# A change to a kernel

A Trainium2 kernel in raw Bass. Each change is traced through the code before it is run; then its result is given, and at the end why.

## The inputs

From the reference program:

~~~python
D_MODEL = 1024
BATCH = 1
SEQ = 512
DEPTH = 2
DEC_BATCH = 1
DEC_SEQ = 64
PAST_LEN = 512
CHUNK = 64
N_A_LAYERS = DEPTH // 2
N_B_LAYERS = DEPTH - N_A_LAYERS
M_HEADS = 8
M_DV = D_MODEL // M_HEADS
M_DK = M_DV // 2
M_IN = 2 * M_HEADS * M_DK + 2 * D_MODEL + 2 * M_HEADS
A_HEADS = 8
A_DH = D_MODEL // (2 * A_HEADS)
N_BUCKETS = 32
MAX_DISTANCE = 128
Q_BLOCK = 128
D_FF = -(-8 * D_MODEL // (3 * 256)) * 256
EPS = 1e-6
NEG_BIG = -1e30
kernel_name = 'yoco_mlstm_diffattn_stream_step'
_drawn_inputs = setup_inputs
def setup_inputs(seed: int = 0) -> dict:
    key = jax.random.key(seed)
    ks = jax.random.split(key, 40)
    def nrm(k, shape, scale):
        return jax.random.normal(k, shape, jnp.float32) * scale
    def gain(k, shape):
        return 1.0 + nrm(k, shape, 0.02)
    fan = D_MODEL ** -0.5
    b_in = nrm(ks[12], (N_A_LAYERS, M_HEADS), 0.1)
    b_f = jnp.linspace(3.0, 6.0, M_HEADS, dtype=jnp.float32)[None, :] + nrm(ks[13], (N_A_LAYERS, M_HEADS), 0.1)
    return {
        'x_prompt': nrm(ks[0], (BATCH, SEQ, D_MODEL), 1.0),
        'x_sample': nrm(ks[1], (DEC_BATCH, DEC_SEQ, D_MODEL), 1.0),
        'c_prompt': nrm(ks[2], (BATCH, D_MODEL), 1.0),
        'c_sample': nrm(ks[3], (DEC_BATCH, D_MODEL), 1.0),
        'state_mlstm_C': nrm(ks[4], (N_A_LAYERS, DEC_BATCH, M_HEADS, M_DK, M_DV), 0.1),
        'state_mlstm_n': nrm(ks[5], (N_A_LAYERS, DEC_BATCH, M_HEADS, M_DK), 0.1),
        'state_mlstm_m': jax.random.uniform(ks[6], (N_A_LAYERS, DEC_BATCH, M_HEADS), jnp.float32, 0.0, 2.0),
        'cache_k': nrm(ks[7], (DEC_BATCH, PAST_LEN, A_HEADS, 2, A_DH), 1.0),
        'cache_v': nrm(ks[8], (DEC_BATCH, PAST_LEN, A_HEADS, 2 * A_DH), 1.0),
        'ada_w': nrm(ks[9], (DEPTH, D_MODEL, 6 * D_MODEL), 0.5 * fan),
        'ada_b': nrm(ks[10], (DEPTH, 6 * D_MODEL), 0.02),
        'norm_g': gain(ks[11], (DEPTH, 2, D_MODEL)),
        'mlstm_w_in': nrm(ks[14], (N_A_LAYERS, D_MODEL, M_IN), fan),
        'mlstm_b_gates': jnp.concatenate([b_in, b_f], axis=-1),
        'mlstm_head_g': gain(ks[15], (N_A_LAYERS, M_HEADS, M_DV)),
        'mlstm_w_out': nrm(ks[16], (N_A_LAYERS, D_MODEL, D_MODEL), fan),
        'kv_norm_g': gain(ks[17], (D_MODEL,)),
        'w_k': nrm(ks[18], (D_MODEL, D_MODEL), fan),
        'w_v': nrm(ks[19], (D_MODEL, D_MODEL), fan),
        'k_norm_g': gain(ks[20], (A_DH,)),
        'attn_w_q': nrm(ks[21], (N_B_LAYERS, D_MODEL, D_MODEL), fan),
        'q_norm_g': gain(ks[22], (N_B_LAYERS, A_DH)),
        'attn_lambda': nrm(ks[23], (N_B_LAYERS, 4, A_DH), 0.1),
        'attn_head_g': gain(ks[24], (N_B_LAYERS, 2 * A_DH)),
        'attn_w_o': nrm(ks[25], (N_B_LAYERS, D_MODEL, D_MODEL), fan),
        'rel_bias': nrm(ks[26], (N_BUCKETS, A_HEADS), 0.5),
        'ffn_w_gate': nrm(ks[27], (DEPTH, D_MODEL, D_FF), fan),
        'ffn_w_up': nrm(ks[28], (DEPTH, D_MODEL, D_FF), fan),
        'ffn_w_down': nrm(ks[29], (DEPTH, D_FF, D_MODEL), D_FF ** -0.5),
    }
def setup_inputs(seed=0):
    import zlib
    import numpy as np
    out = dict(_drawn_inputs(seed))
    spreads = {}
    factors = {'mlstm_head_g': 8.0,
     'kv_norm_g': 2.85,
     'k_norm_g': 2.943,
     'q_norm_g': 8.0,
     'attn_head_g': 99.202,
     'cache_v': 35.438}
    for name, (base, spread) in spreads.items():
        noise = np.random.default_rng([zlib.crc32(name.encode()), seed]).standard_normal(out[name].shape)
        drawn = base * np.exp(spread * noise) if base else spread * noise
        out[name] = __import__('jax').numpy.asarray(drawn.astype(out[name].dtype))
    for name, factor in factors.items():
        out[name] = (out[name] * factor).astype(out[name].dtype)
    return out
~~~

## The kernel

This version passes the check below. Parts that the changes do not touch are left out, as marked.

~~~python
import math
from contextlib import ExitStack
import numpy as np
import concourse.bass as bass
from concourse import mybir
F32 = mybir.dt.float32
F32R = mybir.dt.float32r
ALU = mybir.AluOpType
ACT = mybir.ActivationFunctionType
AX = mybir.AxisListType
P = 128
D = 1024
KT = D // P
TP, TS = 512, 64
T = TP + TS
HT = T // 2
PH = TP - HT
TW = T + 2
TT = 5
H = 8
DK = 64
# ... lines 22 to 64 left out
        self.eng, self.sem, self.n, self.turns = eng, sem, 0, 0
# ... lines 66 to 68 left out
    def wait(self, but=0):
        self.eng.wait_ge(self.sem, self.turns + (self.n - but))
def loop(eng, count, body, steps=None, per_turn=0):
# ... lines 72 to 81 left out
        steps.n, steps.turns = start + per_turn * count, 0
def build(nc, x_in, cond, consts, small, oh_line, table, w_stream, w_down, ada_w, c0n_in, kcache, vcache,
          line_dram, y_out, cp_out, cs_out, m_out, k_out, vp_out, vs_out):
    with ExitStack() as ctx:
        sem = lambda name: ctx.enter_context(nc.semaphore(name))
        psum = ctx.enter_context(nc.psum_tensor("psum", [P, 8, 512], F32))
        base = -(-nc.sbuf_base // 32) * 32
        top = [base]
        def at(name, shape, offset, dt=F32):
# ... lines 91 to 132 left out
        qk = at("qk", [P, 8, T], off)
        kw = at("kw", [P, TT, H, DK], off + 8 * T * 4)
        vm = at("vm", [P, TT, H, 130], off + (8 * T + TT * H * DK) * 4)
        assert (8 * T + TT * H * (DK + 130)) * 4 <= 2 * FH * T * 4
        long_rows = at("long_rows", [H, 4, T], buf_at[1])
        qw = at("qw", [P, 4, TW], buf_at[1] + 4 * TW * 4)
        dec = at("dec", [P, H, TW], buf_at[1] + half_act)
# ... lines 140 to 161 left out
        bias_s = at("bias_s", [P, 2, T], qn_off + 12 * T)
        bias_p = [at(f"bias_p{s}", [P, 512], off) for s, off in enumerate((ring_at, o1))]
        kc_sb = [at(f"kc_sb{s}", [P, PAST], off + 2048) for s, off in enumerate((ring_at, o1))]
        vc_sb = [at(f"vc_sb{s}", [P, 4, P], off + 4096) for s, off in enumerate((ring_at, o1))]
        sc = at("sc", [P, 3, 1024], o1 + 6144)
        atr = at("atr", [P, 2, 512], o1 + 18432)
        selr = at("selr", [P, 2, DK], o1 + 22528)
        q_sb = at("q_sb", [P, 2, T], o1 + 23040)
        zq, yq, tq = (at(f"q_norm{n}", [P, T], o1 + 23040 + (8 + 4 * n) * T) for n in range(3))
        spare = o1 + 2 * half_act - TW * 4
        spare_at = spare // 32 * 32
        skip = (spare - spare_at) // 4
        assert spare_at >= o1 + 23040 + 20 * T
        o_late = [at(f"o_late{h}", [P, T], key_at[h]) for h in range(4, H)]
        o_place = [at("o_early", [P, T], key_at[0])] * 2 + [at("o_third", [P, T], key_at[2]), o_late[0]] + o_late
        early_hi = [at("early_hi0", [P, skip + T], spare_at, F32R)[:, skip:skip + T]]
        early_hi += [at(f"early_hi{h}", [P, T], values_at + (h - 1) * T * 4, F32R) for h in range(1, 4)]
        early_lo = [at(f"early_lo{h}", [P, T], key_at[n], F32R) for h, n in enumerate((1, 3, 0, 2))]
        ident = cst[:, C_ID:C_ID + P]
        one_col = cst[:, C_ONE:C_ONE + 1]
        cs_in = tmp[:, 5, 0:2 * KT].rearrange("p (k g) -> p k g", g=2)
        cs_tiles = [cst[:, C_HEAD:C_HEAD + P].rearrange("p (k c) -> p k c", c=32),
                    cst[:, C_MEAN + 32:C_MEAN + P].rearrange("p (k c) -> p k c", c=32),
                    cs_last[:, :].unsqueeze(1)]
        cs_col = lambda k: cs_tiles[0][:, k, :] if k < 4 else cs_tiles[1][:, k - 4, :] if k < 7 else cs_last[:, :]
        mean_sq = cst[:, C_MEAN:C_MEAN + 1].broadcast_to([P, P])
        LAMC, VEC = tiny[:, 0:1], tiny[:, 1:2]
        halves = lambda bank, lo=0, n=HT: psum[:, bank:bank + 2, lo:lo + n]
        as2 = lambda ap: ap.rearrange("p (a b) -> p a b", a=2)
        def head_part(part, h, c0=0, c1=T):
            return (early_hi, early_lo)[part][h][:, c0:c1] if h < 4 else act[BUF[A_O]][part][:, h, c0:c1]
        cond_ready, params_ready, line_in = sem("cond_ready"), sem("params_ready"), sem("line_in")
        x_in_sem = [sem(f"x_in{c}") for c in range(4)]
        mod_first = sem("mod_first")
        line_stored, line_done, line_mm = sem("line_stored"), sem("line_done"), sem("line_mm")
        line_back, line_spread = sem("line_back"), sem("line_spread")
        ada_first_in = [sem(f"ada_first_in{g}") for g in range(ADA_START // 2)]
# ... lines 199 to 204 stand in the diff
        unit_done = sem("unit_done")
        evac = [sem(f"evac{s}") for s in range(2)]
        v_tail, v_tail_lo, samples_ready = sem("v_tail"), sem("v_tail_lo"), sem("samples_ready")
        sq_ready, acc_done, ms_ready, ms_read, y0_ready, rstd_ready = (
            sem(n) for n in ("sq_ready", "acc_done", "ms_ready", "ms_read", "y0_ready", "rstd_ready"))
        hi_ready = [sem(f"hi_ready{a}") for a in range(7)]
        lo_ready = [sem(f"lo_ready{a}") for a in range(7)]
        waited = sem("waited")
        dve_step, act_step, pool_step = sem("dve_step"), sem("act_step"), sem("pool_step")
        sg_ready, hf_ready, hhi_ready, hid_ready = (
            sem(n) for n in ("sg_ready", "hf_ready", "hhi_ready", "hid_ready"))
        absf_ready, log_ready, rows_ready, floor_ready, c0n_loaded, m_stored = (
            sem(n) for n in ("absf_ready", "log_ready", "rows_ready", "floor_ready", "c0n_loaded", "m_stored"))
        c_zero = sem("c_zero")
        rows_stored, dec_masked, dec_ready, qw_ready = (
            sem(n) for n in ("rows_stored", "dec_masked", "dec_ready", "qw_ready"))
        rows_in = [sem(f"rows_in{g}") for g in range(2)]
        vones, acol_mm, wnew_ready, ktr_ready, kw_ready = (
            sem(n) for n in ("vones", "acol_mm", "wnew_ready", "ktr_ready", "kw_ready"))
        s_ready, p_ready, state_mm, state_out, state_stored = (
            sem(n) for n in ("s_ready", "p_ready", "state_mm", "state_out", "state_stored"))
        den_read, ssq_ready, z_ready, fy_ready, f_ready, hn_act, hn_dve, turned, vn_ready = (
            sem(n) for n in ("den_read", "ssq_ready", "z_ready", "fy_ready", "f_ready", "hn_act", "hn_dve", "turned", "vn_ready"))
        ksq_ready, kms_ready, ky_ready, kz_ready, k_ready = (
            sem(n) for n in ("ksq_ready", "kms_ready", "ky_ready", "kz_ready", "k_ready"))
        rcol_ready, kv_stored, mask_ready = sem("rcol_ready"), sem("kv_stored"), sem("mask_ready")
        lam_dot, lam_exp, xr_ready = sem("lam_dot"), sem("lam_exp"), sem("xr_ready")
        q_half_mm, q_half_read = sem("q_half_mm"), sem("q_half_read")
        diag_ready, wexp_ready, pv_done = sem("diag_ready"), sem("wexp_ready"), sem("pv_done")
        stream_in = [sem(f"stream_in{s}") for s in range(2)]
        sc_mm, scored, exped, weighted, at_mm, at_ready, av_done = (
            sem(n) for n in ("sc_mm", "scored", "exped", "weighted", "at_mm", "at_ready", "av_done"))
        o_out, osq_ready, oms_ready, oz_ready, oy_ready, ov_ready = (
            sem(n) for n in ("o_out", "osq_ready", "oms_ready", "oz_ready", "oy_ready", "ov_ready"))
        o_half_mm, o_half_read, o_done, o_x = sem("o_half_mm"), sem("o_half_read"), sem("o_done"), sem("o_x")
        y_stored = sem("y_stored")
        first_gate = sem("first_gate")
# ... lines 242 to 245 left out
            if name in SUM_NO:
                return w_sum4[:, :, :] if name == "S4" else w_sum[:, SUM_NO[name] - 1]
            tiles = raw[:, (d + int(name[1]) - 1) % 2, :].rearrange("p (k c) -> p k c", c=P)
            return tiles[:, int(name[2]) - 1:2 * MK:2, :]
        def product_used(eng, hf, g):
            n, j = divmod(g, 7)
            if j < 6:
                eng.wait_ge(ring_used, 24 * hf + 6 * n + j + 1)
            else:
                eng.wait_ge(unit_done, U_FFN1 + hf * FFN_HALF + 2 * FH + 2 * n + 2)
        def ring_free(eng, hf, g):
            if g >= 4:
                product_used(eng, hf, g - 4)
            else:
                eng.wait_ge(unit_done, U_FFN1 + hf * FFN_HALF + 2 * FH - (g < 2))
        R_IG, R_F, R_T, R_B, R_A, R_MU, R_NEG, R_W = range(8)
        R_FLOOR = R_T
        short_rows = tmp[0:H, 0:4, :]
        row = lambda r, c0=0, c1=T: (short_rows if r < R_A else long_rows)[:, r % 4, c0:c1]
        acol = tiny[:, 8:48].rearrange("p (t h) -> p t h", h=H)
        wnew = tiny[:, 48:88].rearrange("p (t h) -> p t h", h=H)
        ssq, den5, z5, y5, t5, f5 = (tiny[:, c:c + TT] for c in (88, 93, 98, 103, 108, 113))
        floor = tmp[:, 3, 128:168].rearrange("p (t h) -> p t h", h=H)
        keep = tmp[:, 3, 168:184].rearrange("p (a j) -> p a j", j=4)
        ends = tmp[0:H, 4, 0:40].rearrange("p (t h) -> p t h", h=H)
        wend = tmp[0:H, 4, 40:44]
        tmp_at = c0n_at - 6 * T * 4
        samples = [at(f"samples{n}", [P, KT, P], off, F32R) for n, off in enumerate((tmp_at + (4 * T + 64) * 4, c0n_at))]
        cp_sb = [at("cp_sb", [P, 2, 129], tail_at[3]), tmp[:, 3, 184:442].rearrange("p (q e) -> p q e", q=2)]
        pbuf, sg = tmp[:, 0:2, :], tmp[:, 4:6, :]
        hn = [tmp[:, 2, j * P:(j + 1) * P] for j in range(4)] + [tmp[0:TS, 3, 0:P]]
        hv = rstd
        rcol = tiny[:, 120:125]
        zcol, ycol, tcol = tiny[:, 125:130], tiny[:, 130:135], tiny[:, 135:140]
        mx, nmx, den, rec = (tiny[:, c:c + 6].rearrange("p (g c) -> p g c", c=2) for c in (140, 146, 152, 158))
        lam4 = tiny[:, 164:168]
        EPSC = tiny[:, 170:171]
# ... lines 283 to 289 stand in the diff
        by_unit = lambda ap: ap.rearrange("p (u c) -> p u c", c=32)
        block = ctx.enter_context(nc.Block())
        def wait_evac(eng, u0, i=0):
            if u0 // 2 > 0:
                eng.wait_ge(evac[u0 % 2], i + u0 // 2)
        def separate(eng):
            eng.sem_inc(waited, 1)
        @block.sync
        def _(sp):
            def load_unit(u0, i=0):
                src, blocks = (w_down, FH) if is_down(u0) else (w_stream, KT)
                if u0 >= 2:
                    sp.wait_ge(lo_split, i * 2 + (u0 - 1))
                sp.dma_start(raw[:, u0 % 2, 0:blocks * P], src[i * 2 + stream_index(u0)]).then_inc(raw_in[u0 % 2], 16)
            def load_ada(n0, i=0):
                p = (n0 - ADA_START) // 2
                if p >= 1:
                    sp.wait_ge(ada_mv, i + p)
                sp.dma_start(ada_ring[:, n0 % 2].rearrange("p k c -> p (k c)"), ada_w[i * 2 + n0]).then_inc(ada_in[n0 % 2], 16)
            def load_quad(q, parts):
                if q == 0:
                    sp.wait_ge(unit_done, U_OUT + 8)
                else:
                    sp.wait_ge(quad_mv, q)
                for j in parts:
                    sp.dma_start(ada_quad[:, j].rearrange("p k c -> p (k c)"), ada_w[ADA_QUADS + 4 * q + j]).then_inc(quad_in, 16)
            def load_pairs(u0, pairs, ada0=None):
                def pair(i):
                    for j in range(2):
                        load_unit(u0 + j, i)
                        if ada0 is not None:
                            load_ada(ada0 + j, i)
                loop(sp, pairs, pair)
            sp.dma_start(cs_in, cond).then_inc(cond_ready, 16)
            sp.dma_start(oh_sb[:, :], oh_line).then_inc(line_in, 16)
            sp.dma_start(tab_sb[:, :], table).then_inc(line_in, 16)
            for c in range(4):
# ... lines 327 to 343 left out
            for a in range(2):
                if a == 0:
                    sp.wait_ge(c_zero, 1)
                sp.dma_start(c0n[a * DK:(a + 1) * DK, :, a, :], c0n_in[:, a::2, :]).then_inc(c0n_loaded, 16)
# ... lines 348 to 350 left out
            def load_rows(h):
                if h == 0:
                    sp.wait_ge(rows_stored, 32)
                    sp.wait_ge(line_stored, 16)
                    sp.dma_start(m_out, row(R_MU, TP - 1)).then_inc(m_stored, 16)
                a, p = h % 2, h // 2
                sp.dma_start(dec[:, h, 0:T], line_dram[h, 1:2, 0:T].broadcast_to([P, T])).then_inc(rows_in[h // 4], 16)
                sp.dma_start(qw[a * DK:(a + 1) * DK, p, P:T], line_dram[h, 2:3, P:T].broadcast_to([DK, T - P])).then_inc(rows_in[h // 4], 16)
# ... lines 359 to 543 left out
        def _(pe):
            mm = pe.matmul
            def project(u0, i, parts, nk=KT, shift=0, ready=None, bank=None, k0=0, k1=None, weights=None, free=None):
# ... lines 547 to 555 left out
                for k in range(k0, nk if k1 is None else k1):
                    if ready:
                        pe.wait_ge(ready[0], ready[1] + k)
                    for n, (wp, ap) in enumerate(SPLIT3):
                        for half in range(2):
                            n_cols = HT + 2 * (half and shift)
                            last = mm(psum[:, b + half, 0:n_cols], weights[wp][:, k, :],
# ... lines 563 to 566 left out
            def matvec(rows, w, done):
                for k in range(KT):
                    for j in range(4):
                        r = slice(32 * j, 32 * j + 32)
                        last = mm(by_unit(rows[r]), cs_col(k), w(k)[:, :, r], start=(k == 0), stop=(k == KT - 1))
                last.then_inc(done, 1)
            def modulate(p):
                for half in range(2):
                    pe.wait_ge(ada_in[half], 16 * (p + 1))
                matvec(pair_rows(p), lambda k: ada_ring[:, :, k, :], ada_mv)
# ... lines 577 to 580 left out
            def project_values(u0, a, tails, ada0=None, between=None, free=None, banks=(range(TT), range(TT))):
                parts, pairs = act[BUF[a]], samples[tails // 2]
                for nh in range(2):
                    for kp in range(4):
# ... lines 585 to 587 left out
                        for kk in range(2):
                            k = 2 * kp + kk
                            for tt in range(TT):
# ... lines 591 to 602 left out
                                for n, (wp, ap) in enumerate(products):
                                    w = w_parts[s][wp][:, 4 * kk:4 * kk + 4].rearrange("p k c -> p (k c)")
                                    tokens = pairs[:, k, :] if ap == 2 else parts[ap][:, k, t0:t0 + P]
                                    last = mm(psum[:, banks[nh][tt], :], tokens, w,
                                              start=(k == 0 and n == 0), stop=(k == KT - 1 and n == len(products) - 1))
                        last.then_inc(unit_done, 1)
                        if ada0 is not None and kp % 2 == 1:
                            modulate(ada0 + 2 * nh + kp // 2)
                        if between is not None:
                            between(4 * nh + kp)
            def norm_sums(n):
                pe.wait_ge(acc_done, 8 * n + 8)
                for half in range(2):
                    last = mm(psum[:, 6 + half, 0:HT], mean_sq,
# ... lines 617 to 619 left out
            for half in range(2):
                n = LINE // 2
                mm(psum[0:H, 2 + half, 0:n], tab_sb[:, :], oh_sb[:, half * n:(half + 1) * n],
# ... lines 623 to 644 left out
            pe.wait_ge(mod_first, KT)
            project(U_Q + 1, 0, act[0], weights=w_q1)
            modulate(0)
            for p in range(1, 4):
                project(U_Q + 2 * p, 0, act[0])
                project(U_Q + 2 * p + 1, 0, act[0])
                modulate(p)
            def columns():
                pe.wait_ge(floor_ready, 1)
                for r, c in ((R_A, 0), (R_FLOOR, 40)):
                    for tt in range(TT):
                        n = P if tt < 4 else TS
                        pe.transpose(psum[0:n, 6, c + 8 * tt:c + 8 * tt + 8], row(r, tt * P, tt * P + n), ident[0:H, 0:H])
                pe.wait_ge(diag_ready, 1)
                mm(psum[:, 6, 80:120], one_col[0:H].broadcast_to([H, P]), ends, start=True, stop=True)
                for h in range(H):
                    o, c = DK * (h % 2), 120 + 4 * (h // 2)
                    last = mm(psum[o:o + DK, 6, c:c + 4], ident[0:H, h:h + 1].broadcast_to([H, DK]), wend, start=True, stop=True)
                last.then_inc(acol_mm, 1)
            def turn_keys(tt):
                if tt >= TT:
                    return
                n = P if tt < 4 else TS
                if tt == 0:
                    pe.wait_ge(wexp_ready, 1)
                    pe.wait_ge(evac[0], 5)
                    pe.wait_ge(evac[1], 4)
                else:
                    pe.wait_ge(kw_ready, tt)
                for f in range(4):
                    last = pe.transpose(psum[0:n, 6, f * P:(f + 1) * P], qk[:, 4 + f, tt * P:tt * P + n], ident)
                last.then_inc(ktr_ready, 1)
            columns()
            project_values(U_V, A_IN, 0, ada0=4, between=turn_keys)
            pe.wait_ge(v_tail, 2)
            pe.wait_ge(vones, 1)
            pe.wait_ge(kw_ready, TT)
# ... lines 682 to 694 stand in the diff
                    pe.wait_ge(state_out, p)
                for j in range(TT):
                    n = P if j < 4 else TS
                    b, c = (3, TS + 129 * j) if j < 3 else (4, P + 129 * (j - 3))
                    for a in range(2):
                        last = mm(psum[a * DK:(a + 1) * DK, b, c:c + 129], kw[0:n, j, 2 * p + a, :], vm[0:n, j, 2 * p + a, 0:129],
                                  start=True, stop=True)
                last.then_inc(state_mm, 1)
            def core_values(h):
                a, p = h % 2, h // 2
                pe.wait_ge(p_ready, h + 1)
                pe.wait_ge(state_out, p + 1)
                pe.wait_ge(qw_ready, p + 1)
# ... lines 708 to 713 stand in the diff
                        mm(out_tile(j), qw[:, p, j * P:j * P + n], c_sb[j - 1][:, a, :] if j < 4 else c0n[:, p, a, :], start=True, stop=False)
                    last = mm(out_tile(j), pbuf[:, h % 2, j * P:j * P + n], vm[:, j, h, 0:129], start=(j == 0), stop=True)
                last.then_inc(pv_done, 1)
            def core_turn(h):
                pe.wait_ge(hn_act, h + 1)
                pe.wait_ge(hn_dve, h + 1)
                for j in range(4):
                    pe.transpose(psum[:, 6, j * P:(j + 1) * P], hn[j], ident)
                pe.transpose(psum[:, 7, 0:TS], hn[4], ident[0:TS, 0:TS]).then_inc(turned, 1)
# ... lines 723 to 729 stand in the diff
                if h >= 1:
                    core_turn(h - 1)
                project(U_O + h, 0, act[0], bank=0, k0=6)
                if h % 2 == 0:
# ... lines 734 to 741 stand in the diff
            project(U_OUT, 0, act[1], ready=(lo_ready[A_HN], 1), k0=5, k1=KT - 1)
            project(U_OUT + 1, 0, act[1], k1=2)
            project(U_OUT, 0, act[1], ready=(lo_ready[A_HN], 1), k0=KT - 1)
            project(U_OUT + 1, 0, act[1], k0=2)
            pe.wait_ge(mod_ready, 2)
            modulate(12)
            for p in range(1, 4):
                project(U_OUT + 2 * p, 0, act[1])
                project(U_OUT + 2 * p + 1, 0, act[1])
                modulate(12 + p)
            def mixed(j, ap, k):
                even, odd = 2 * k, 2 * k + 1
                return (hid[ap][:, even, 0:HT],
                        hid[ap][:, odd, 0:HT],
                        hid[0][:, even, HT:T] if ap else mix_hi[:, 2, k],
                        hid[1][:, even, HT:T] if ap else mix_hi[:, 3, k],
                        (mix_lo if ap else mix_hi)[:, 0, k],
                        (mix_lo if ap else mix_hi)[:, 1, k],
                        hid[ap][:, odd, HT:T])[j]
            def out_pair(hf, n):
                d, tiles = U_FFN1 + hf * FFN_HALF + 2 * FH + 2 * n, FH * (2 + hf)
                b0, b1, b2 = ((4, 5, 6), (7, 0, 1))[n % 2]
                read = 32 * hf + 8 * n
                def product(j, bank, stop=True):
                    g = 7 * n + j
                    pe.wait_ge(ring_lo, 28 * hf + g + 1)
                    for k in range(MK):
                        for i, (wp, ap) in enumerate(SPLIT3):
                            last = mm(psum[:, bank, 0:HT], w_ring[:, (g + 2) % 4, wp, k, :], mixed(j, ap, k),
                                      start=(k == 0 and i == 0), stop=(stop and k == MK - 1 and i == 2))
                    return last
                def last_tile(j, half, bank, start=False):
                    for i, (wp, ap) in enumerate(SPLIT3):
                        last = mm(psum[:, bank, 0:HT], w_last[j][:, wp, :], hid[ap][:, 2 * MK, half * HT:(half + 1) * HT],
                                  start=(start and i == 0), stop=(i == 2))
                    return last
                if n >= 2:
# ... lines 779 to 854 left out
            def head_sums(c0, i=0):
# ... lines 856 to 861 left out
                for half in range(2):
                    last = mm(psum[:, 6 + half, 0:HT], cst[:, C_BLK:C_BLK + P], ksq[:, half * HT:(half + 1) * HT],
                              start=True, stop=True)
                last.then_inc(kms_ready, 1)
            def att_scores(g):
# ... lines 867 to 877 left out
                if qt < 4:
                    nk = (qt + 1) * P
                    for c in range(2):
                        r = slice(DK * c, DK * c + DK)
                        last = mm(psum[:, b + c, 0:nk], q_sb[r, h % 2, qt * P:(qt + 1) * P], kt_sb[h][r, 0:nk], start=True, stop=True)
                else:
                    for c in range(2):
                        r = slice(DK * c, DK * c + DK)
                        q = q_sb[r, h % 2, TP:T]
                        mm(psum[r, b, 0:HT], q, kc_sb[h % 2][r, 0:HT], start=True, stop=True)
                        mm(psum[r, b + 1, 0:PAST - HT], q, kc_sb[h % 2][r, HT:PAST], start=True, stop=True)
                        last = mm(psum[r, b + 1, PAST - HT:HT], q, kt_sb[h][r, TP:T], start=True, stop=True)
# ... lines 890 to 895 left out
            for tt in range(TT):
                t0 = min(tt * P, T - P)
                last = mm(psum[:, 4, tt:tt + 1], tmp[:, 1, t0:t0 + P], cst[:, C_MEAN:C_MEAN + 1], start=True, stop=True)
            last = mm(psum[0:TS, 4, 4:5], tmp[:, 1, TP:T], cst[:, C_MEAN:C_MEAN + 1], start=True, stop=True)
# ... lines 900 to 924 left out
            def query_part(n, i0, i1):
# ... lines 926 to 934 left out
                for i in range(i0, i1):
# ... lines 936 to 938 left out
                    last = mm(psum[:, 7, 0:n_cols], w_parts[u % 2][wp][:, j // 3, :],
# ... lines 940 to 944 left out
            def query_sums(n):
# ... lines 946 to 949 left out
                mm(psum[:, 6, :], cst[:, C_BLK:C_BLK + P], ksq[:, 0:TP], start=True, stop=True)
            def query_sums_sample(n, late=False):
                if n >= 2:
                    pe.wait_ge(at_ready, 5 * n - 6 + late)
                mm(psum[:, 4, 384:448], cst[:, C_BLK:C_BLK + P], ksq[:, TP:T], start=True, stop=True).then_inc(kms_ready, 1)
            def att_turn(g):
# ... lines 956 to 971 left out
                else:
                    for kt in range(5):
                        n = P if kt < 4 else TS
                        last = mm(psum[0:n, 4, kt * DK:(kt + 1) * DK], p[:, kt * P:kt * P + n], selr[:, h % 2, :],
                                  start=True, stop=True)
                last.then_inc(at_mm, 1)
            def att_values(g):
# ... lines 979 to 984 left out
                if qt < 4:
                    for kt in range(qt + 1):
                        last = mm(psum[:, 5, qt * P:(qt + 1) * P], v_sb[h // 4][:, kt, h % 4 * P:(h % 4 + 1) * P],
                                  atr[:, g % 2, kt * P:(kt + 1) * P], start=(kt == 0), stop=(kt == qt))
                else:
                    for kt in range(5):
                        n = P if kt < 4 else TS
                        w = vc_sb[h % 2][:, kt, :] if kt < 4 else v_sb[h // 4][0:TS, 4, h % 4 * P:(h % 4 + 1) * P]
                        last = mm(psum[:, 4, 448:512], w, atr[0:n, g % 2, kt * DK:(kt + 1) * DK], start=(kt == 0), stop=(kt == 4))
                last.then_inc(av_done, 1)
            def att_sums(h):
# ... lines 996 to 999 left out
                mm(psum[:, 6, :], mean_sq, tmp[:, 0, 0:TP], start=True, stop=True)
            def att_sums_sample(h, late=False):
                pe.wait_ge(o_out, h + 1)
                pe.wait_ge(at_ready, min(5 * H, 5 * h + 6 + late))
                mm(psum[:, 4, 448:512], mean_sq, tmp[:, 0, TP:T], start=True, stop=True).then_inc(oms_ready, 1)
            def out_part(f):
# ... lines 1006 to 1015 left out
                for k in range(4):
                    for i, (wp, ap) in enumerate(SPLIT3):
                        last = mm(psum[:, 7 if n < 3 else c, 0:HT], w_parts[u % 2][wp][:, 4 * j + k, :],
# ... lines 1019 to 1024 left out
            def out_tile(n, j, k, bank, start, last_k=False):
                u, part = U_AO + n, OUT_PARTS[n][1]
                for i, (wp, ap) in enumerate(SPLIT3):
                    for half in range(2):
                        last = mm(psum[:, bank + half, 0:HT], w_parts[u % 2][wp][:, 4 * j + k, :],
# ... lines 1030 to 1090 left out
        def _(sa):
            steps = Steps(sa, act_step)
            af = sa.activation
            grp = ((0, 0, TP), (1, TP, T))
# ... lines 1095 to 1142 left out
            for m in range(8):
                u = U_Q + m
                sa.wait_ge(unit_done, u + 1)
                af(as2(qk[:, m, :]), halves(2 * (u % 2)), ACT.Copy, scale=1.0 if m < 4 else DK ** -0.5).then_inc(evac[u % 2], 1)
# ... lines 1147 to 1166 left out
            def decay(g):
                sa.wait_ge(dec_masked, g + 1)
                for h in range(4 * g, 4 * g + 4):
                    for j in range(TT):
                        n = P if j < 4 else TS
                        e = dec[0:n, h, j * P:j * P + n]
# ... lines 1173 to 1175 left out
            af(samples[0][:, :, 0:TS], act[0][0][:, :, TP:T].bitcast(F32), ACT.Copy).then_inc(samples_ready, 1)
# ... lines 1177 to 1201 left out
            for h in range(H + 1):
# ... lines 1203 to 1218 left out
                if h == H - 1:
                    sa.wait_ge(state_out, 4)
                    for a in range(2):
                        r = slice(a * DK, (a + 1) * DK)
# ... lines 1223 to 1326 left out
            af(samples[1][:, :, 0:TS], act[BUF[A_KV]][0][:, :, TP:T].bitcast(F32), ACT.Copy).then_inc(samples_ready, 1)
# ... lines 1328 to 1346 left out
            def query_z(n):
                sa.wait_ge(kms_ready, H + n + 1)
                sa.wait_ge(k_ready, H + n)
                af(zq[:, TP:T], psum[:, 4, 384:448], ACT.Identity, bias=EPSC)
                af(zq[:, 0:TP], psum[:, 6, :], ACT.Identity, bias=EPSC).then_inc(kz_ready, 1)
# ... lines 1352 to 1367 left out
            def att_by_key(g):
# ... lines 1369 to 1372 left out
                n = (qt + 1) * P if qt < 4 else 4 * DK
                last = af(atr[:, g % 2, 0:n], psum[:, 4, 0:n], ACT.Copy)
                if qt == 4:
                    last = af(atr[0:TS, g % 2, n:n + DK], psum[0:TS, 4, n:n + DK], ACT.Copy)
                last.then_inc(at_ready, 1)
            def out_sample(h):
# ... lines 1379 to 1381 left out
                af(tmp[:, 5, TP:T], psum[:, 4, 448:512], ACT.Copy)
            def out_prompt(h):
                af(tmp[:, 5, 0:TP], psum[:, 5, :], ACT.Copy).then_inc(o_out, 1)
# ... lines 1385 to 1388 left out
            def z_sample(h):
# ... lines 1390 to 1392 left out
                af(tmp[:, 1, TP:T], psum[:, 4, 448:512], ACT.Identity, bias=EPSC, scale=D / P)
            def z_prompt(h):
                af(tmp[:, 1, 0:TP], psum[:, 6, :], ACT.Identity, bias=EPSC, scale=D / P).then_inc(oz_ready, 1)
# ... lines 1396 to 1438 left out
                if (p, s) in hi_at:
                    head_hi(hi_at[p, s])
            att_by_key(5 * H - 2)
            att_by_key(5 * H - 1)
            out_sample(H - 1)
            out_prompt(H - 1)
            head_hi(H - 2)
            z_sample(H - 1)
            z_prompt(H - 1)
            head_guess(H - 1)
            head_hi(H - 1)
            shift_hi(A_FFN1, LAYER + SH_B)
            feed(U_AO, N_FFN1, [(A_FFN1, gain_of(3))], ready=o_x)
            norm_guess(N_FFN1)
            sa.wait_ge(kv_stored, 192)
            hidden_mixed(0)
            sa.wait_ge(unit_done, U_FFN1 + FFN_HALF)
            hidden_mixed(1)
            for n in range(KT // 2):
                sa.wait_ge(block_read, 32 + 8 * n + 7)
                sa.dma_start(y_out[:, 2 * n + 1], x[:, 2 * n + 1, :]).then_inc(y_stored, 16)
                sa.dma_start(y_out[:, 2 * n, 0:HT], x[:, 2 * n, 0:HT]).then_inc(y_stored, 16)
                sa.wait_ge(block_read, 32 + 8 * n + 8)
                sa.dma_start(y_out[:, 2 * n, HT:T], x[:, 2 * n, HT:T]).then_inc(y_stored, 16)
            sa.wait_ge(m_stored, 16)
            sa.wait_ge(state_stored, 128)
            sa.wait_ge(y_stored, 16 * (3 * KT // 2))
        @block.vector
        def _(ve):
            steps = Steps(ve, dve_step)
            grp = ((0, 0, TP), (1, TP, T))
            parts3 = ((0, 0, HT, 0), (1, 0, PH, 0), (1, PH, HT, 1))
            tt_, ts_, stt = ve.tensor_tensor, ve.tensor_scalar, ve.scalar_tensor_tensor
            def set_gain(n, c):
                return stt(out=gain[:, n], in0=mod[:, 8 * c:8 * c + 8, :], scalar=1.0,
                           in1=sml[:, S_NG + 16 * n:S_NG + 16 * n + 16].rearrange("p (m g) -> p m g", g=2),
                           op0=ALU.add, op1=ALU.mult)
            def modulation(n0, n1, done, norm=None):
# ... lines 1477 to 1484 stand in the diff
                    steps(last)
                    steps.wait()
                    last = set_gain(*norm)
                last.then_inc(mod_ready, 1)
                ve.wait_ge(mod_ready, done)
            def modulation_four(q, i=0):
                ve.wait_ge(quad_mv, i + (q + 1))
                ve.transpose(quad_cols, quad_rows).then_inc(quad_free, 1)
                ve.wait_ge(quad_free, i + (q + 2))
                n0 = ADA_QUADS + 4 * q
                tt_(mod[:, bass.ds(i * 4 + n0, 4), :], by_unit(quad_cols)[:, :, 0:2],
                    sml[:, bass.ds(i * 8 + (S_ADAB + 2 * n0), 8)].rearrange("p (m g) -> p m g", g=2), ALU.add).then_inc(quad_mod, 1)
            def newton(y, z, t, out):
                steps(tt_(t, y, y, ALU.mult))
                steps.wait()
                steps(stt(out=t, in0=t, scalar=-0.5, in1=z, op0=ALU.mult, op1=ALU.mult))
                steps.wait()
                return stt(out=out, in0=t, scalar=1.5, in1=y, op0=ALU.add, op1=ALU.mult)
            def norm_rstd(n):
                ve.wait_ge(ms_ready, n + 1 + (n > N_KV))
                ts_(as2(tmp[:, 2, :]), halves(6), EPS, None, ALU.add).then_inc(ms_read, 1)
                ve.wait_ge(ms_read, n + 1 + (n > N_KV))
                ve.wait_ge(y0_ready, n + 1 + (n > N_KV))
                newton(rstd[:, :], tmp[:, 2, :], tmp[:, 3, :], rstd[:, :]).then_inc(rstd_ready, 1)
                ve.wait_ge(rstd_ready, n + 1)
            def acc_clear(sums=0):
                if sums:
                    ve.wait_ge(ms_ready, sums)
                steps(ve.memset(tmp[:, 1, :], 0.0))
                steps.wait()
            def acc_tile(n, m0, i=0):
                ve.wait_ge(sq_ready, i * 2 + (8 * n + m0 + 1))
                if 8 * n + m0 > 0:
                    ve.wait_ge(acc_done, i * 2 + (8 * n + m0))
                sq = tmp[:, (0, 3, 4)[m0 % 3] if n == N_IN else 0, :]
                tt_(tmp[:, 1, :], tmp[:, 1, :], sq, ALU.add).then_inc(acc_done, 1)
            def shift_lo(a, c):
# ... lines 1522 to 1626 left out
            for c0, c1 in ((0, TP), (TP, T)):
# ... lines 1628 to 1632 left out
            for c0, c1, m0 in ((0, TP, 0.0), (TP, T, sml[0:H, S_M0:S_M0 + 1])):
# ... lines 1634 to 1639 left out
            steps(ts_(row(R_W, TP), row(R_NEG, TP), sml[0:H, S_M0:S_M0 + 1], None, ALU.add))
            steps.wait()
            tt_(row(R_MU), row(R_MU), row(R_B), ALU.add).then_inc(rows_ready, 1)
            ve.tensor_copy(samples[0][:, :, TS:P], act[0][1][:, :, TP:T].bitcast(F32)).then_inc(samples_ready, 1)
# ... lines 1644 to 1656 left out
            steps(ts_(qgs, sml[:, S_QG:S_QG + 1], DK ** -0.5, None, ALU.mult))
# ... lines 1658 to 1661 left out
            steps(ve.memset(tmp[TS:P, 0:2, TP:T], 0.0))
            steps(tt_(ends[:, 0:4], row(R_NEG, 0, TP).rearrange("p (t c) -> p t c", c=P)[:, :, P - 1:P].broadcast_to([H, 4, H]),
                      ident[0:H, 0:H].unsqueeze(1).broadcast_to([H, 4, H]), ALU.mult))
            steps(ts_(ends[:, 4], ident[0:H, 0:H], row(R_NEG, T - 1), None, ALU.mult))
            steps(ve.tensor_copy(wend[:, 0:3], row(R_W, P, TP).rearrange("p (t c) -> p t c", c=P)[:, :, P - 1]))
# ... lines 1667 to 1679 left out
            def weigh_keys(tt):
                n = P if tt < 4 else TS
                ve.wait_ge(ktr_ready, tt + 1)
                tt_(kw[0:n, tt], psum[0:n, 6, :].rearrange("p (h d) -> p h d", h=H),
                    wnew[0:n, tt].unsqueeze(2).broadcast_to([n, H, DK]), ALU.mult).then_inc(kw_ready, 1)
            def mask(g):
                ve.wait_ge(rows_in[g], 128)
                hs = slice(4 * g, 4 * g + 4)
                for h in range(4 * g, 4 * g + 4):
                    e = dec[:, h, 0:TP].rearrange("p (j c) -> p j c", c=P)
                    tt_(e, e, cst[:, C_CAUSAL:C_CAUSAL + P].unsqueeze(1).broadcast_to([P, 4, P]), ALU.add)
                last = tt_(dec[0:TS, hs, TP:T], dec[0:TS, hs, TP:T],
                           cst[0:TS, C_CAUSAL:C_CAUSAL + TS].unsqueeze(1).broadcast_to([TS, 4, TS]), ALU.add)
                last.then_inc(dec_masked, 1)
                for p in range(2 * g, 2 * g + 2):
                    tt_(qw[:, p, P:T], qw[:, p, P:T], qk[:, p, P:T], ALU.mult).then_inc(qw_ready, 1)
            for tt in range(3):
                weigh_keys(tt)
            mixer_values(0)
            for tt in range(3, TT):
                weigh_keys(tt)
            mask(0)
            mask(1)
            mixer_values(1)
            def core_den(h):
                ve.wait_ge(pv_done, h + 1)
                steps(ve.tensor_copy(den5[:, 0:3], psum[:, 6, P:3 * 129:129]))
                steps(ve.tensor_copy(den5[:, 3:4], psum[:, 7, P:129]))
                ve.tensor_copy(den5[0:TS, 4:5], psum[0:TS, 7, 129 + P:258]).then_inc(den_read, 1)
                steps.wait()
                ve.wait_ge(den_read, h + 1)
                steps(stt(out=t5, in0=den5, scalar=-1.0, in1=den5, op0=ALU.mult, op1=ALU.max))
                steps.wait()
                steps(stt(out=t5, in0=t5, scalar=1e18, in1=floor[:, :, h], op0=ALU.min, op1=ALU.max))
                steps.wait()
                steps(stt(out=t5, in0=t5, scalar=EPS, in1=t5, op0=ALU.mult, op1=ALU.mult))
                ve.wait_ge(ssq_ready, h + 1)
                steps.wait()
                steps(stt(out=z5, in0=ssq, scalar=1.0 / P, in1=t5, op0=ALU.mult, op1=ALU.add))
                steps.wait()
                ts_(z5, z5, 1e-36, None, ALU.max).then_inc(z_ready, 1)
                ve.wait_ge(z_ready, h + 1)
                ve.wait_ge(fy_ready, h + 1)
                newton(y5, z5, t5, f5).then_inc(f_ready, 1)
            def core_norm(h):
                ve.wait_ge(f_ready, h + 1)
                ts_(hn[3], psum[:, 7, 0:P], f5[:, 3:4], None, ALU.mult)
                ts_(hn[4], psum[0:TS, 7, 129:129 + P], f5[0:TS, 4:5], None, ALU.mult).then_inc(hn_dve, 1)
# ... lines 1728 to 1735 stand in the diff
                add = lambda j: psum[:, 3, TS + 129 * j:TS + 129 * j + 129] if j < 3 else psum[:, 4, P:P + 129]
                for a, r in halves2:
                    steps(ve.tensor_copy(c_sb[0][r, a, :], add(0)[r]))
                if p == 0:
                    ve.wait_ge(c0n_loaded, 32)
                for a, r in halves2:
                    steps(stt(out=cs_sb[p // 2][r, p % 2, :], in0=c0n[r, p, a, :], scalar=keep[r, p, 3:4], in1=psum[r, 4, P + 129:P + 258],
                              op0=ALU.mult, op1=ALU.add))
                for j in range(1, 4):
                    for a, r in halves2:
                        steps.wait(but=0 if (j, a) == (3, 1) else 3 if j == 1 else 1)
                        last = stt(out=c_sb[j][r, a, :] if j < 3 else cp_sb[p // 2][r, p % 2, :], in0=c_sb[j - 1][r, a, :],
                                   scalar=keep[r, p, j - 1:j], in1=add(j)[r], op0=ALU.mult, op1=ALU.add)
                        if (j, a) < (3, 1):
                            steps(last)
                last.then_inc(state_out, 1)
            def core_gate(h):
                u = U_O + h
                ve.wait_ge(turned, h + 1)
                ve.wait_ge(evac[u % 2], u // 2 + 1)
                for c0, c1, src in ((0, TP, psum[:, 6, :]), (TP, T, psum[:, 7, 0:TS])):
                    last = stt(out=hv[:, c0:c1], in0=src, scalar=sml[:, S_MHG + h:S_MHG + h + 1], in1=sg[:, h % 2, c0:c1],
                               op0=ALU.mult, op1=ALU.mult)
                last.then_inc(vn_ready, 1)
            def gated_lo(h):
                ve.wait_ge(vn_ready, h + 1)
                ve.wait_ge(hi_ready[A_HN], h + 1)
                tt_(act[1][1][:, h, 0:T], hv[:, :], act[1][0][:, h, 0:T].bitcast(F32), ALU.subtract).then_inc(lo_ready[A_HN], 1)
            modulation(16, 32, 1)
            for h in range(H + 1):
                if h >= 1:
                    core_den(h - 1)
                    core_norm(h - 1)
                if h < H:
                    core_weight(h)
                    if h % 2 == 0:
                        core_state(h // 2)
                if h >= 1:
# ... lines 1774 to 1846 left out
            ve.tensor_copy(samples[1][:, :, TS:P], act[BUF[A_KV]][1][:, :, TP:T].bitcast(F32)).then_inc(samples_ready, 1)
# ... lines 1848 to 1894 left out
            def att_weight(g):
# ... lines 1896 to 1907 left out
                else:
                    ts_(selr[:, h % 2, :], cst[:, C_SEL2:C_SEL2 + DK], r[:, 0:1], VEC, ALU.mult, ALU.mult).then_inc(weighted, 1)
# ... lines 1910 to 2169 left out
_OUTS = {"y": (P, KT, T), "cp": (DK, H * 129), "cs": (DK, H * 129), "m": (H, TS + 1), "k": (P, H, T), "vp": (P, 4, D), "vs": (TS, D)}
def kernel(**inputs):
# ... lines 2172 to 2183 left out
    vp = vp.transpose(1, 0, 2).reshape(TP, H, P)
    vs = vs.reshape(TS, H, P)
    cp, cs = (c.reshape(DK, H, 129).transpose(1, 0, 2) for c in (cp, cs))
    return (y[None, :TP], y[None, TP:],
            cp[None, None, :, :, 0:P], cp[None, None, :, :, P], m[None, None, :, 0], k[None, :TP], vp[None],
            cs[None, None, :, :, 0:P], cs[None, None, :, :, P], m[None, None, :, TS], k[None, TP:], vs[None])
~~~

## The check

Each version is built for the chip and then run in the instruction-level simulator with its race detector on. The run must end, and the outputs must be finite and agree with the reference within bounds. A version can fail by a data race, a semaphore race, a deadlock, NaN or inf, wrong values, a read of memory that it has not written, or a refusal by the build. The simulator fills memory that was never written with NaN and refuses most reads of bytes that still belong to an earlier tile.

## Change 1, to the kernel above

~~~diff
--- before.py
+++ after.py
@@ -199,6 +199,7 @@
         ada_in = [sem(f"ada_in{s}") for s in range(2)]
         first_mv, xm_ready, cs_zero, ada_mv = (sem(n) for n in ("first_mv", "xm_ready", "cs_zero", "ada_mv"))
         silu_ready, mod_ready = sem("silu_ready"), sem("mod_ready")
+        rows_turned = sem("rows_turned")
         quad_in, quad_mv, quad_free, quad_mod = (sem(n) for n in ("quad_in", "quad_mv", "quad_free", "quad_mod"))
         raw_in = [sem(f"raw_in{s}") for s in range(2)]
         hi_split, lo_split = sem("hi_split"), sem("lo_split")
@@ -283,7 +284,8 @@
         qgs, ahg = tiny[:, 168:169], tiny[:, 169:170]
         shift_sb = tiny[:, 172:176].rearrange("p (s g) -> p s g", g=2)
         first_rows = lambda g: psum[:, 4 + g % 4, 0:64]
-        pair_rows = lambda p, n=1: psum[:, 5, 64 * (p % 8):64 * (p % 8) + 64 * n]
+        late_rows = [psum[:, 7, 258 + 64 * n:322 + 64 * n] for n in range(3)] + [psum[:, 4, 400:464]]
+        pair_rows = lambda p: late_rows[p - 8] if 8 <= p < 12 else psum[:, 5, 64 * (p % 8):64 * (p % 8) + 64]
         quad_rows = psum[:, 4, 0:4 * 32]
         first_cols = [tmp[:, 5, 64 * c:64 * c + 64] for c in (1, 2)]
         quad_cols = tmp[:, 0, 0:4 * 32]
@@ -682,13 +684,17 @@
             wait_evac(pe, U_O)
             wait_evac(pe, U_O + 1)
             out_tile = lambda j: psum[:, 6, 129 * j:129 * j + 129] if j < 3 else psum[:, 7, 0:129] if j == 3 else psum[0:TS, 7, 129:258]
-            def core_scores(h):
-                o = DK * (h % 2)
-                q, k = qk[o:o + DK, h // 2], qk[o:o + DK, 4 + h // 2]
-                pe.wait_ge(p_ready, h)
+            def core_scores(p):
+                q, k = ([qk[a * DK:(a + 1) * DK, n + p] for a in range(2)] for n in (0, 4))
+                if p == 0:
+                    pe.wait_ge(rows_turned, 1)
+                pe.wait_ge(p_ready, 2 * p)
                 for j in range(4):
-                    mm(psum[:, 2, j * P:(j + 1) * P], k[:, j * P:(j + 1) * P], q[:, j * P:(j + 1) * P], start=True, stop=True)
-                mm(psum[0:TS, 3, 0:TS], k[:, TP:T], q[:, TP:T], start=True, stop=True).then_inc(s_ready, 1)
+                    for a in range(2):
+                        mm(psum[:, (2, 5)[a], j * P:(j + 1) * P], k[a][:, j * P:(j + 1) * P], q[a][:, j * P:(j + 1) * P], start=True, stop=True)
+                for a in range(2):
+                    last = mm(psum[0:TS, 4 - a, 0:TS], k[a][:, TP:T], q[a][:, TP:T], start=True, stop=True)
+                last.then_inc(s_ready, 2)
             def core_state(p):
                 if p >= 1:
                     pe.wait_ge(p_ready, 2 * p)
@@ -708,6 +714,8 @@
                 pe.wait_ge(vn_ready, h)
                 if h == 0:
                     pe.wait_ge(c0n_loaded, 32)
+                if h % 2 == 1:
+                    modulate(8 + h // 2)
                 for j in range(TT):
                     n = P if j < 4 else TS
                     if j > 0:
@@ -723,7 +731,7 @@
             for h in range(H):
                 if h % 2 == 0:
                     core_state(h // 2)
-                core_scores(h)
+                    core_scores(h // 2)
                 if h >= 1:
                     pe.wait_ge(evac[(U_O + h - 1) % 2], (U_O + h - 1) // 2 + 1)
                 project(U_O + h, 0, act[0], bank=0, k1=6)
@@ -734,8 +742,6 @@
                     pe.wait_ge(state_out, h // 2 + 1)
                 if h == 1:
                     pe.wait_ge(mod_ready, 1)
-                if h % 2 == 1:
-                    modulate(8 + h // 2)
                 core_values(h)
             project(U_OUT, 0, act[1], ready=(lo_ready[A_HN], 1), k1=5)
             core_turn(H - 1)
@@ -1477,8 +1483,13 @@
                 p, units = (n0 - ADA_START) // 2, n1 - n0
                 cols = rstd[:, 0:32 * units]
                 ve.wait_ge(ada_mv, p + units // 2)
-                steps(ve.transpose(cols, pair_rows(p, units // 2)))
-                steps.wait()
+                if p == 8:
+                    for c, n, rows in ((0, 192, psum[:, 7, 258:450]), (192, 64, late_rows[3])):
+                        steps(ve.transpose(cols[:, c:c + n], rows))
+                    steps.wait()
+                else:
+                    ve.transpose(cols, psum[:, 5, 64 * (p % 8):64 * (p % 8) + 32 * units]).then_inc(rows_turned, 1)
+                    ve.wait_ge(rows_turned, 1 if p == 0 else 2)
                 last = tt_(mod[:, n0:n1, :], by_unit(cols)[:, :, 0:2],
                            sml[:, S_ADAB + 2 * n0:S_ADAB + 2 * n1].rearrange("p (m g) -> p m g", g=2), ALU.add)
                 if norm:
@@ -1728,8 +1739,8 @@
             def core_weight(h):
                 ve.wait_ge(s_ready, h + 1)
                 ve.wait_ge(dec_ready, h + 1)
-                tt_(pbuf[:, h % 2, 0:TP], psum[:, 2, :], dec[:, h, 0:TP], ALU.mult)
-                tt_(pbuf[0:TS, h % 2, TP:T], psum[0:TS, 3, 0:TS], dec[0:TS, h, TP:T], ALU.mult).then_inc(p_ready, 1)
+                tt_(pbuf[:, h % 2, 0:TP], psum[:, (2, 5)[h % 2], :], dec[:, h, 0:TP], ALU.mult)
+                tt_(pbuf[0:TS, h % 2, TP:T], psum[0:TS, 4 - h % 2, 0:TS], dec[0:TS, h, TP:T], ALU.mult).then_inc(p_ready, 1)
             def core_state(p):
                 ve.wait_ge(state_mm, p + 1)
                 halves2 = [(a, slice(a * DK, (a + 1) * DK)) for a in range(2)]
~~~

### Trace

1. The hunks in order.
- A semaphore `rows_turned` is added.
- `pair_rows` sends p = 8..11 to `late_rows`: bank 7 columns 258:322, 322:386 and 386:450, then bank 4 columns 400:464. Other p keep bank 5.
- `core_scores` goes from per head to per pair. Full score tiles go to bank 2 (a=0) and bank 5 (a=1), sample tiles to bank 4 (a=0) and bank 3 (a=1). It waits on `rows_turned` at p=0 and increments `s_ready` by 2.
- `modulate(8 + h // 2)` moves into `core_values`, behind its waits.
- `core_scores` is called at even h only, and the old `modulate` call is removed.
- `modulation` reads p == 8 with two transposes; other calls use one transpose, `rows_turned` and a wait for 1 or 2.
- `core_weight` picks bank (2, 5)[h % 2] and 4 - h % 2.

2. Do producer and consumer agree on score banks? Head h has a = h % 2. PE writes a=0 to banks 2 and 4, a=1 to banks 5 and 3. DVE at h=0 reads bank 2 and bank 4-0=4; at h=1, banks 5 and 3; at h=7, banks 5 and 3. `q` is `qk[.., p]` and `k` is `qk[.., 4 + p]`, both from partition 64a, so operands share a row group. They match.

3. Semaphore values. `last.then_inc(s_ready, 2)` gives 2, 4, 6, 8. `core_weight(h)` waits for h+1: h=0 and 1 pass after pair 0, h=2 needs 3 and sees 4, h=7 needs 8. PE completes matmuls in program order, so the increment on the last covers all ten. The Trainium skill's overview lists compute semaphores as stepping by 1. Whether the builder objects to 2 is not shown; nothing printed forbids it.

4. Can pair p overwrite scores still being read? `pe.wait_ge(p_ready, 2 * p)` at p=1 requires `core_weight(0)` and `core_weight(1)` complete, and at p=3 six of them. All four banks' score regions have then been read. The overwrite is closed by that wait.

5. Does the early `s_ready` let DVE overwrite `pbuf` while PE reads it? For h=3, slot 1 was last read by `core_values(1)`, issued before pair 1's scores. DVE also runs `core_den(2)`, waiting for `pv_done` 3, before `core_weight(3)`. Reads of slot 1 are finished.

6. Bank 5 at p=0 still holds rows 0..7. PE has issued `modulate(0..3)` after the Q units and 4..7 inside `project_values` (ada0=4, 4+2*nh+kp//2). `modulation(16, 32, 1)` waits on `ada_mv`, transposes bank 5 into `rstd` and increments `rows_turned`; PE waits for it before the first score. That DVE call stands before its core loop and asks for nothing from PE's core, so no cycle forms. `modulate(12)` later writes bank 5 after `mod_ready` 2, long after `p_ready` 8.

7. Banks 3 and 4 are shared by states and scores. State tiles occupy bank 3 columns 64:451 and bank 4 columns 128:386; scores take 0:64 in each; row 11 takes 400:464. No columns overlap. Is there a bank collision? At h=2p PE issues states, then scores, then a projection with bank=0. DVE `core_state(p)` follows `core_weight(2p)`, which waited for the scores, so PE has left both banks. PE returns at `core_state(p+1)` behind `p_ready` 2p+2. The printed `state_out` wait is also in place: `core_values(h)` waits for p+1. DVE itself is in order.

8. Row tiles within PE: consecutive a=0 and a=1 matmuls use row groups 0 and 64. The Trainium skill's PSUM page forbids different row tiles in one bank at a time. The sequence is banks 2,5,2,5,2,5,2,5, then 4, 3: each row group keeps its own banks. The state just before ends on bank 4 with rows 0:64, and the eight score matmuls of banks 2 and 5 stand between it and the next bank 4 write, which is also rows 0:64.

9. `modulate(8)` at h=1 writes bank 7 columns 258:322. Earlier users of bank 7 in the core loop are `out_tile` 3 and 4 and the turned 0:64 of h=0. `vn_ready` 1 follows `core_gate(0)`'s bank 7 read, itself after `turned` 1, after `hn_act` and `hn_dve`. The same holds at h=3, 5 and 7 with `vn_ready` h. `modulate(11)` in bank 4 comes after `state_out` 4 and `p_ready` 8. The bank is free each time.

10. Start flags: `matvec` starts at k=0 per 32-partition quadrant, finishing 8 steps before any output tile. The tile's own start clears bits, not data, so rows at 258:450 survive. Output tile columns end at 258, adjacent but not overlapping. No two groups are open together.

11. Reading rows 8..11: 258 to 450 is 192 columns, three pairs; bank 4 supplies 64; they fill `cols` 0:192 and 192:256 in pair order. 192 and 64 are multiples of 32. `steps.wait()` covers both before the add. Could this read meet PE in bank 7? The call is left out. `hv = rstd` and the transposes write `rstd`, so it must avoid the interval from `core_gate` to the last read of `hv`. A call after the loop follows `turned` 8, with PE then in U_OUT projections. PE waits `mod_ready` 2 before `modulate(12)`, so later use of these banks follows the read.

12. Does moving `modulate` create a cycle through the loader? `load_ada` waits on `ada_mv`, so pair 9's ADA and the following unit wait for `modulate(8)`. The added waits at h=1 are `p_ready` 2, `state_out` 1, `qw_ready` 1 and `vn_ready` 1. `evac` for U_O and `core_turn(0)` precede it on PE; remaining work is DVE `core_weight(1)` and `core_gate(0)`, both satisfiable by scores already issued. Weight-split lines on other engines are left out; nothing printed needs a later unit here.

13. `rows_turned` values: p=0 makes 1, a later non-8 call makes 2; its own wait separates transpose from add. PE's `>= 1` cannot be met by another increment. One extra semaphore on roughly 150 stays below the 256 on the core, of which some are reserved.

14. Weighing: the riskiest new access is `modulate` into bank 7, beside tiles that ACT and DVE read; `vn_ready` h closes it. Bank 5 is closed by `rows_turned`. What remains uncertain is the unseen placement of the p=8 modulation and the increment of 2. The forecast is a pass.

Verdict before the run: it passes the check (chance of passing: 80 in 100).

### Result

The version passed the check. It also gave the right result on a Trainium2 chip.

## Why change 1 passed

A near version failed with a data race:

~~~text
PsumBankConflict: PSUM bank conflict (core 0): PE WRITE(psum) and the earlier PE WRITE(psum) both use PSUM bank 4, partitions 0-31, and nothing orders them: the earlier instruction is PE instruction #1220 and engine PE is only synchronized with PE instructions through #1211. PSUM collision: two Tensor Engine matmuls from different row tiles (stationary operands at SBUF partitions 0 and 64, tiling mode 64x64) write the same PSUM bank quadrant (partitions 0-63 and 0-63) without ordering. The PE array runs different row tiles of one tiling mode concurrently; on trn2 this is NRT error 1004 (PSUM_COLLISION) at 4 or more fp32 columns per matmul and silently wrong sums at 1-2 columns.
[cut]
~~~

From that version to this one:

~~~diff
--- before.py
+++ after.py
@@ -285,5 +285,5 @@
         shift_sb = tiny[:, 172:176].rearrange("p (s g) -> p s g", g=2)
         first_rows = lambda g: psum[:, 4 + g % 4, 0:64]
-        late_rows = [psum[:, 7, 258 + 64 * n:322 + 64 * n] for n in range(3)] + [psum[:, 6, 387:451]]
+        late_rows = [psum[:, 7, 258 + 64 * n:322 + 64 * n] for n in range(3)] + [psum[:, 4, 400:464]]
         pair_rows = lambda p: late_rows[p - 8] if 8 <= p < 12 else psum[:, 5, 64 * (p % 8):64 * (p % 8) + 64]
         quad_rows = psum[:, 4, 0:4 * 32]
@@ -694,5 +694,5 @@
                         mm(psum[:, (2, 5)[a], j * P:(j + 1) * P], k[a][:, j * P:(j + 1) * P], q[a][:, j * P:(j + 1) * P], start=True, stop=True)
                 for a in range(2):
-                    last = mm(psum[0:TS, 3 + a, 0:TS], k[a][:, TP:T], q[a][:, TP:T], start=True, stop=True)
+                    last = mm(psum[0:TS, 4 - a, 0:TS], k[a][:, TP:T], q[a][:, TP:T], start=True, stop=True)
                 last.then_inc(s_ready, 2)
             def core_state(p):
@@ -1741,5 +1741,5 @@
                 ve.wait_ge(dec_ready, h + 1)
                 tt_(pbuf[:, h % 2, 0:TP], psum[:, (2, 5)[h % 2], :], dec[:, h, 0:TP], ALU.mult)
-                tt_(pbuf[0:TS, h % 2, TP:T], psum[0:TS, 3 + h % 2, 0:TS], dec[0:TS, h, TP:T], ALU.mult).then_inc(p_ready, 1)
+                tt_(pbuf[0:TS, h % 2, TP:T], psum[0:TS, 4 - h % 2, 0:TS], dec[0:TS, h, TP:T], ALU.mult).then_inc(p_ready, 1)
             def core_state(p):
                 ve.wait_ge(state_mm, p + 1)
~~~

The tightest place is the seam between `core_state(p)` and `core_scores(p)` on PE. The last state matmuls (j = 4) take `kw[0:n, j, 2 * p + a, :]` with n = 64, so row tile 0, and write bank 4. The scores follow with no wait that covers those matmuls. The sample scores have stationary operands at partition 0 (a = 0) and 64 (a = 1). `psum[0:TS, 4 - a, 0:TS]` sends a = 0 to bank 4, the same row tile as the state. It sends a = 1 to bank 3, where the three state tiles before it contract over all 128 rows.

The near version wrote `3 + a`, so the a = 1 tile entered bank 4 from partition 64. The message gives exactly that: bank 4, stationary operands at 0 and 64, mode 64x64, partitions 0-63 on both sides. The earlier instruction, #1220, is likely the a = 0, j = 4 state matmul; the message names no source line. For the detector, the eight full score matmuls and the a = 0 sample between them did not order the pair.

The deciding rule, from the message and the PSUM page: different row tiles of one tiling mode must not write one bank quadrant unordered. `core_weight` reads with the matching `4 - h % 2`. This version also gave the right result on the chip.

The trace in hindsight. Step 8 decided it: the state ends on bank 4 from rows 0:64 and the next bank 4 write is "also rows 0:64". Its other remark, that eight score matmuls "stand between", gets no credit from the detector: the near version had them too and was refused.

Step 10, "No two groups are open together", is false: `matvec` keeps four open in one bank, one per 32-partition quadrant, which the PSUM page calls independent.

Step 12, "both satisfiable by scores already issued", is false for `core_gate(0)`, which waits on `turned` and `evac`.

Step 11 rested on the left-out p = 8 call, step 12 on left-out split lines, and step 13's "roughly 150" is a guess. The result settles those doubts for this run and step 3's doubt about an increment of 2.

To carry over. When score tiles of two heads with stationary operands at partitions 0 and 64 are issued together, list for each bank the row tile of the preceding unordered matmul as well as those of the new ones. Matmuls in between do not count as ordering for the detector.
